# Batched product of a and transposed b, sixteen 512-by-512 matrices

A Trainium2 kernel in Tile, and a series of changes to it. Each change is traced through the code, then its result is given.

The kernel multiplies sixteen 512x512 matrices `a` by the transposes of `b`, two batches (one pair) at a time, over eight pairs. The sync engine loads fp32 inputs into seven `ld` slots and the vector engine casts them to bf16 in `ha` and `hb`. The tensor engine transposes 128x128 blocks into four `tp` PSUM banks, the scalar engine copies the `a` blocks into `ta`, and the vector engine copies the `b` blocks into `tb`. Matmuls then accumulate over four `ko` steps into four `ps` banks, which the scalar engine copies into seven `ob` slots for the stores. Ordering between engines is by hand-placed semaphores: most only count up, while the tensor engine's `take` waits for a count and subtracts it so that its loop body repeats.

## The reference

~~~python
import numpy as np
def setup_inputs():
    batch, m, k, n = 16, 512, 512, 512
    return {
        "a": np.random.randn(batch, m, k).astype(np.float32),
        "b": np.random.randn(batch, n, k).astype(np.float32),
    }
def reference(a: np.ndarray, b: np.ndarray) -> np.ndarray:
    return np.matmul(a, b.transpose(0, 2, 1)).astype(np.float32)
import numpy as _np_drawn
_drawn = setup_inputs
def setup_inputs():
    _np_drawn.random.seed(41569602)
    return _drawn()
~~~

## The kernel

This version passes the check below.

~~~python
from contextlib import ExitStack
import concourse.bass as bass
import concourse.tile as tile
from concourse import bass_utils, mybir
from concourse._compat import with_exitstack
from concourse.masks import make_identity
@with_exitstack
def kernel_body(
    ctx: ExitStack,
    tc: tile.TileContext,
    a: bass.AP,
    b: bass.AP,
    out: bass.AP,
):
    nc = tc.nc
    P = 128
    batch, M, K = a.shape
    _, N, _ = b.shape
    J = M // P
    KO = K // P
    HP = P // 2
    pairs = batch // 2
    f32 = mybir.dt.float32
    bf16 = mybir.dt.bfloat16
    NL = 7
    NO = 7
    ORDER = "LLLLLLLSLLLLSLSSLSLSLLSSSSSSSSS"
    def sbuf(name, shape, dtype):
        return ctx.enter_context(nc.sbuf_tensor(name, shape, dtype))
    def sem(name):
        return tc.alloc_semaphore(name)
    with tc.tile_critical(no_gpsimd_drain=True):
        ident = sbuf("ident", [P, P], bf16)
        ld = [sbuf(f"ld{i}", [P, 2 * J, K], f32) for i in range(NL)]
        ha = sbuf("ha", [P, 2 * J, K], bf16)
        hb = sbuf("hb", [P, 2 * J, K], bf16)
        ta = sbuf("ta", [P, KO, 2 * J * P], bf16)
        tb = sbuf("tb", [P, KO, 2 * J * P], bf16)
        ob = [sbuf(f"ob{i}", [P, J, N], f32) for i in range(NO)]
        tp = ctx.enter_context(nc.psum_tensor("tp", [P, 4, 2 * J, P], bf16))
        ps = ctx.enter_context(nc.psum_tensor("ps", [P, 4, N], f32))
        s_set = sem("s_set")
        s_ld = [sem(f"s_ld{i}") for i in range(NL)]
        s_second = [sem(f"s_second{i}") for i in range(2)]
        s_st = [sem(f"s_st{i}") for i in range(NO)]
        s_half = sem("s_half")
        s_ca = sem("s_ca")
        s_cb = sem("s_cb")
        s_ta = sem("s_ta")
        s_tb = sem("s_tb")
        s_ea = sem("s_ea")
        s_eb = sem("s_eb")
        s_mm = sem("s_mm")
        s_pv = sem("s_pv")
        s_out = sem("s_out")
        nc.gpsimd.memset(ident[:], 0.0).then_inc(s_set, 1)
        nc.gpsimd.wait_ge(s_set, 1)
        nc.gpsimd.affine_select(
            out=ident[:], in_=ident[:], compare_op=mybir.AluOpType.not_equal, fill=1.0,
            base=0, pattern=[[-1, P]], channel_multiplier=1,
        ).then_inc(s_set, 1)
        n_ld, n_st = 0, 1
        for what in ORDER:
            if what == "L":
                u, slot = n_ld // 2, n_ld % NL
                src = (a if n_ld % 2 == 0 else b)[2 * u:2 * u + 2].rearrange(
                    "e (p j) k -> (e p) j k", j=2 * J
                )
                if n_ld >= NL:
                    v = (n_ld - NL) // 2
                    if (n_ld - NL) % 2 == 0:
                        nc.sync.wait_ge(s_half, 2 * v + 2)
                    else:
                        nc.sync.wait_ge(s_tb, KO * v + 1)
                if n_ld < 2:
                    nc.sync.dma_start(
                        ld[slot][:, :J, :], src[:, :J, :]
                    ).then_inc(s_ld[slot], 16)
                    nc.sync.dma_start(
                        ld[slot][:, J:, :], src[:, J:, :]
                    ).then_inc(s_second[slot], 16)
                else:
                    nc.sync.dma_start(ld[slot][:], src).then_inc(s_ld[slot], 16)
                n_ld += 1
            else:
                slot = n_st % NO
                nc.sync.wait_ge(s_out, n_st + 1)
                nc.sync.dma_start(
                    out[n_st].rearrange("(p j) n -> p j n", j=J), ob[slot][:]
                ).then_inc(s_st[slot], 16)
                n_st += 1
        for u in range(pairs):
            for x, (h, s_c) in enumerate(((ha, s_ca), (hb, s_cb))):
                n = 2 * u + x
                nc.vector.wait_ge(s_ld[n % NL], 16 * (n // NL + 1))
                nc.vector.tensor_copy(
                    out=h[:, :J, :], in_=ld[n % NL][:, :J, :]
                ).then_inc(s_half, 1)
                if n < 2:
                    nc.vector.wait_ge(s_second[n], 16)
                nc.vector.tensor_copy(
                    out=h[:, J:, :], in_=ld[n % NL][:, J:, :]
                ).then_inc(s_c, 1)
            for ko in range(KO):
                nc.vector.wait_ge(s_tb, KO * u + ko + 1)
                nc.vector.tensor_copy(
                    out=tb[:, ko, :],
                    in_=tp[:, (2 * ko + 1) % 4].rearrange("k j p -> k (j p)"),
                ).then_inc(s_eb, 1)
        for u in range(pairs):
            for ko in range(KO):
                nc.scalar.wait_ge(s_ta, KO * u + ko + 1)
                for e in range(2):
                    c = nc.scalar.copy(
                        out=ta[:, ko, e * J * P:(e + 1) * J * P].rearrange(
                            "k (j p h) -> k j p h", j=J, h=2
                        ),
                        in_=tp[:, (2 * ko) % 4, :, e * HP:(e + 1) * HP].rearrange(
                            "k (h j) p -> k j p h", h=2
                        ),
                    )
                c.then_inc(s_ea, 1)
            for e in range(2):
                i = 2 * u + e
                if i >= NO:
                    nc.scalar.wait_ge(s_st[i % NO], 16 * (i // NO))
                for j in range(J):
                    nc.scalar.wait_ge(s_mm, J * i + j + 1)
                    c = nc.scalar.copy(
                        out=ob[i % NO][:, j, :].rearrange("m (p j) -> m p j", j=2 * J),
                        in_=ps[:, j, :].rearrange("m (j p) -> m p j", j=2 * J),
                    )
                    if j == J - 1:
                        c.then_inc(s_out, 1)
                    elif e == 0 or j == 0:
                        c.then_inc(s_pv, 1)
                    if i == 1 and j == 0:
                        nc.scalar.wait_ge(s_out, 1)
                        nc.scalar.dma_start(
                            out[0].rearrange("(p j) n -> p j n", j=J), ob[0][:]
                        ).then_inc(s_st[0], 16)
        def take(s, n):
            nc.tensor.wait_ge(s, n).then_inc(s, -n)
        nc.tensor.wait_ge(s_set, 2)
        with nc.Fori(
            0, pairs, engines=[nc.tensor.engine], head_slot={nc.tensor.engine: 24}
        ):
            for ko in range(KO):
                for x, (h, s_c, s_t, s_e) in enumerate(
                    ((ha, s_ca, s_ta, s_ea), (hb, s_cb, s_tb, s_eb))
                ):
                    if ko == 0:
                        take(s_c, 1)
                    if ko >= 2:
                        take(s_e, 1)
                    for j in range(2 * J):
                        t = nc.tensor.transpose(
                            tp[:, (2 * ko + x) % 4, j, :], h[:, j, ko * P:(ko + 1) * P],
                            ident[:],
                        )
                    t.then_inc(s_t, 1)
            take(s_ea, 2)
            take(s_eb, 2)
            for e in range(2):
                for j in range(J):
                    if e == 1:
                        take(s_pv, 1)
                    for ko in range(KO):
                        t = nc.tensor.matmul(
                            ps[:, j, :],
                            ta[:, ko, (e * J + j) * P:(e * J + j + 1) * P],
                            tb[:, ko, :].rearrange("k (j p) -> k j p", j=2 * J)[
                                :, :, e * HP:(e + 1) * HP
                            ],
                            start=(ko == 0),
                            stop=(ko == KO - 1),
                        )
                    t.then_inc(s_mm, 1)
    with tc.tile_critical(no_gpsimd_drain=True):
        for n in range(batch - NO, batch):
            nc.gpsimd.wait_ge(s_st[n % NO], 16 * (n // NO + 1))
_INS = ['a', 'b']
_OUTS = [((16, 512, 512), 'float32')]
def kernel(**inputs):
    import numpy as _np
    import concourse.bacc as _bacc
    import concourse.tile as _tile
    from concourse import mybir as _mybir
    from concourse.bass_utils import run_bass_kernel_spmd as _run
    nc = _bacc.Bacc("TRN2", target_bir_lowering=False, num_devices=1)
    arrays, args = {}, []
    for name in _INS:
        a = _np.ascontiguousarray(inputs[name])
        if a.dtype.kind in "iu":
            a = a.astype(_np.int64)
        arrays[f"in_{name}_dram"] = a
        args.append(nc.dram_tensor(f"in_{name}_dram", a.shape, _mybir.dt.from_np(a.dtype), kind="ExternalInput").ap())
    for i, (shape, dtype) in enumerate(_OUTS):
        dt = _mybir.dt.from_np(_np.dtype(dtype))
        args.append(nc.dram_tensor(f"out_{i}_dram", shape, dt, kind="ExternalOutput").ap())
    with _tile.TileContext(nc) as tc:
        kernel_body(tc, *args)
    r = _run(nc, [arrays], core_ids=[0])
    got = tuple(r.results[0][f"out_{i}_dram"] for i in range(len(_OUTS)))
    return got[0]
~~~

## The check

Each version is built for the chip and then run in the instruction-level simulator with its race detector on. The run must end, and the outputs must be finite and agree with the reference within bounds. A version can fail by a data race (a PSUM bank conflict among them), a semaphore race, a deadlock, NaN or inf, wrong values, a read of memory that it has not written, or a refusal by the build. The simulator fills memory that was never written with NaN and refuses most reads of bytes that still belong to an earlier tile. Tile gives a tile its slot at its first write; tiles of one tag take their slots in the order in which the code first writes them, while other ready work may be reordered; a deadlock over slots is found when the kernel is built.

## Change 1, to the kernel above

~~~diff
--- before.py
+++ after.py
@@ -24,13 +24,14 @@
     bf16 = mybir.dt.bfloat16
     NL = 7
     NO = 7
-    ORDER = "LLLLLLLSLLLLSLSSLSLSLLSSSSSSSSS"
+    ORDER = "LLLLLLSLLSLSSLSLLLSLSSLLSSSSSSSS"
     def sbuf(name, shape, dtype):
         return ctx.enter_context(nc.sbuf_tensor(name, shape, dtype))
     def sem(name):
         return tc.alloc_semaphore(name)
     with tc.tile_critical(no_gpsimd_drain=True):
         ident = sbuf("ident", [P, P], bf16)
+        zero = sbuf("zero", [P, P], f32)
         ld = [sbuf(f"ld{i}", [P, 2 * J, K], f32) for i in range(NL)]
         ha = sbuf("ha", [P, 2 * J, K], bf16)
         hb = sbuf("hb", [P, 2 * J, K], bf16)
@@ -40,8 +41,9 @@
         tp = ctx.enter_context(nc.psum_tensor("tp", [P, 4, 2 * J, P], bf16))
         ps = ctx.enter_context(nc.psum_tensor("ps", [P, 4, N], f32))
         s_set = sem("s_set")
+        s_warm = sem("s_warm")
         s_ld = [sem(f"s_ld{i}") for i in range(NL)]
-        s_second = [sem(f"s_second{i}") for i in range(2)]
+        s_ld0 = sem("s_ld0_second")
         s_st = [sem(f"s_st{i}") for i in range(NO)]
         s_half = sem("s_half")
         s_ca = sem("s_ca")
@@ -59,7 +61,8 @@
             out=ident[:], in_=ident[:], compare_op=mybir.AluOpType.not_equal, fill=1.0,
             base=0, pattern=[[-1, P]], channel_multiplier=1,
         ).then_inc(s_set, 1)
-        n_ld, n_st = 0, 1
+        nc.gpsimd.memset(zero[:], 0.0).then_inc(s_set, 1)
+        n_ld = n_st = 0
         for what in ORDER:
             if what == "L":
                 u, slot = n_ld // 2, n_ld % NL
@@ -72,32 +75,35 @@
                         nc.sync.wait_ge(s_half, 2 * v + 2)
                     else:
                         nc.sync.wait_ge(s_tb, KO * v + 1)
-                if n_ld < 2:
-                    nc.sync.dma_start(
-                        ld[slot][:, :J, :], src[:, :J, :]
-                    ).then_inc(s_ld[slot], 16)
-                    nc.sync.dma_start(
-                        ld[slot][:, J:, :], src[:, J:, :]
-                    ).then_inc(s_second[slot], 16)
+                if n_ld == 0:
+                    nc.sync.dma_start(ld[0][:, :J, :], src[:, :J, :]).then_inc(s_ld[0], 16)
+                    nc.sync.dma_start(ld[0][:, J:, :], src[:, J:, :]).then_inc(s_ld0, 16)
                 else:
                     nc.sync.dma_start(ld[slot][:], src).then_inc(s_ld[slot], 16)
                 n_ld += 1
             else:
                 slot = n_st % NO
+                if n_st == 0:
+                    nc.sync.wait_ge(s_warm, 16)
                 nc.sync.wait_ge(s_out, n_st + 1)
                 nc.sync.dma_start(
                     out[n_st].rearrange("(p j) n -> p j n", j=J), ob[slot][:]
                 ).then_inc(s_st[slot], 16)
                 n_st += 1
+        for n in range(batch - NO, batch):
+            nc.sync.wait_ge(s_st[n % NO], 16 * (n // NO + 1))
         for u in range(pairs):
-            for x, (h, s_c) in enumerate(((ha, s_ca), (hb, s_cb))):
+            for x, (h, s_c, s_t) in enumerate(((ha, s_ca, s_ta), (hb, s_cb, s_tb))):
                 n = 2 * u + x
-                nc.vector.wait_ge(s_ld[n % NL], 16 * (n // NL + 1))
+                landed = 16 * (n // NL + 1)
+                nc.vector.wait_ge(s_ld[n % NL], landed)
+                if u:
+                    nc.vector.wait_ge(s_t, KO * u)
                 nc.vector.tensor_copy(
                     out=h[:, :J, :], in_=ld[n % NL][:, :J, :]
                 ).then_inc(s_half, 1)
-                if n < 2:
-                    nc.vector.wait_ge(s_second[n], 16)
+                if n == 0:
+                    nc.vector.wait_ge(s_ld0, 16)
                 nc.vector.tensor_copy(
                     out=h[:, J:, :], in_=ld[n % NL][:, J:, :]
                 ).then_inc(s_c, 1)
@@ -107,6 +113,11 @@
                     out=tb[:, ko, :],
                     in_=tp[:, (2 * ko + 1) % 4].rearrange("k j p -> k (j p)"),
                 ).then_inc(s_eb, 1)
+        nc.scalar.wait_ge(s_set, 3)
+        nc.scalar.wait_ge(s_ld0, 16)
+        nc.scalar.dma_start(
+            out[0].rearrange("(p j) n -> p j n", j=J)[:, 0, :P], zero[:]
+        ).then_inc(s_warm, 16)
         for u in range(pairs):
             for ko in range(KO):
                 nc.scalar.wait_ge(s_ta, KO * u + ko + 1)
@@ -134,11 +145,6 @@
                         c.then_inc(s_out, 1)
                     elif e == 0 or j == 0:
                         c.then_inc(s_pv, 1)
-                    if i == 1 and j == 0:
-                        nc.scalar.wait_ge(s_out, 1)
-                        nc.scalar.dma_start(
-                            out[0].rearrange("(p j) n -> p j n", j=J), ob[0][:]
-                        ).then_inc(s_st[0], 16)
         def take(s, n):
             nc.tensor.wait_ge(s, n).then_inc(s, -n)
         nc.tensor.wait_ge(s_set, 2)
~~~

This change reorders the loads and stores in `ORDER`, issues every output store from the sync queue, adds a small zero write to `out[0]` under `s_warm`, loads the second input whole, and adds waits on `s_ta` and `s_tb`. Two things are to be checked: whether the zeros land before the store of `ob[0]` begins, and whether every wait in the new `ORDER` can be met.

`nc.gpsimd.memset(zero[:], 0.0).then_inc(s_set, 1)` is the third increment of `s_set`, and the scalar engine issues its write of `zero` after `nc.scalar.wait_ge(s_set, 3)`. That DMA alone adds to `s_warm`. For `n_st == 0` the sync engine waits for `s_warm` at 16 and `s_out` at 1 before it issues the store. The full 16 means that a DMA's data has landed, so the zeros are in place before `ob[0]` overwrites them.

`ORDER` holds 16 loads and 16 stores. Ahead of store 0 stand 6 loads, of store 1 eight, of stores 2 and 3 nine, of store 4 ten, of store 5 thirteen, of 6 and 7 fourteen, of the rest all 16. Store `n` needs loads up to `2 * (n // 2) + 1`, so all are issued. Load `n_ld` waits on pair `v`, whose loads end at or before `n_ld - 6`, and needs no batch past 5 copied out. Batch `i >= NO` needs store `i - 7`, which stands before store `i`. The new waits ask for `KO * u`, exactly what `u` earlier pairs add. Every wait can be met.

Verdict: it passes the check.

Result: the version passed the check.

## Change 2, to the kernel above

~~~diff
--- before.py
+++ after.py
@@ -89,6 +89,10 @@
                     out[n_st].rearrange("(p j) n -> p j n", j=J), ob[slot][:]
                 ).then_inc(s_st[slot], 16)
                 n_st += 1
+        for n in range(batch - NO, batch - 1):
+            nc.sync.wait_ge(s_st[n % NO], 16 * (n // NO + 1))
+        nc.vector.nop().then_inc(s_eb, 2)
+        nc.vector.wait_ge(s_set, 2)
         for u in range(pairs):
             for x, (h, s_c) in enumerate(((ha, s_ca), (hb, s_cb))):
                 n = 2 * u + x
@@ -107,6 +111,7 @@
                     out=tb[:, ko, :],
                     in_=tp[:, (2 * ko + 1) % 4].rearrange("k j p -> k (j p)"),
                 ).then_inc(s_eb, 1)
+        nc.scalar.nop().then_inc(s_ea, 2)
         for u in range(pairs):
             for ko in range(KO):
                 nc.scalar.wait_ge(s_ta, KO * u + ko + 1)
@@ -141,26 +146,23 @@
                         ).then_inc(s_st[0], 16)
         def take(s, n):
             nc.tensor.wait_ge(s, n).then_inc(s, -n)
-        nc.tensor.wait_ge(s_set, 2)
-        with nc.Fori(
-            0, pairs, engines=[nc.tensor.engine], head_slot={nc.tensor.engine: 24}
-        ):
-            for ko in range(KO):
-                for x, (h, s_c, s_t, s_e) in enumerate(
-                    ((ha, s_ca, s_ta, s_ea), (hb, s_cb, s_tb, s_eb))
-                ):
-                    if ko == 0:
-                        take(s_c, 1)
-                    if ko >= 2:
+        pe = nc.tensor.engine
+        with nc.Fori(0, pairs, engines=[pe]):
+            take(s_ca, 1)
+            take(s_cb, 1)
+            with nc.Fori(0, KO // 2, engines=[pe]) as i:
+                for ko in range(2):
+                    for x, (h, s_t, s_e) in enumerate(((ha, s_ta, s_ea), (hb, s_tb, s_eb))):
                         take(s_e, 1)
-                    for j in range(2 * J):
-                        t = nc.tensor.transpose(
-                            tp[:, (2 * ko + x) % 4, j, :], h[:, j, ko * P:(ko + 1) * P],
-                            ident[:],
-                        )
-                    t.then_inc(s_t, 1)
-            take(s_ea, 2)
-            take(s_eb, 2)
+                        for j in range(2 * J):
+                            t = nc.tensor.transpose(
+                                tp[:, 2 * ko + x, j, :],
+                                h[:, j, bass.ds(i * (2 * P) + ko * P, P)],
+                                ident[:],
+                            )
+                        t.then_inc(s_t, 1)
+            nc.tensor.wait_ge(s_ea, 2)
+            nc.tensor.wait_ge(s_eb, 2)
             for e in range(2):
                 for j in range(J):
                     if e == 1:
@@ -177,8 +179,7 @@
                         )
                     t.then_inc(s_mm, 1)
     with tc.tile_critical(no_gpsimd_drain=True):
-        for n in range(batch - NO, batch):
-            nc.gpsimd.wait_ge(s_st[n % NO], 16 * (n // NO + 1))
+        nc.sync.wait_ge(s_st[(batch - 1) % NO], 16 * ((batch - 1) // NO + 1))
 _INS = ['a', 'b']
 _OUTS = [((16, 512, 512), 'float32')]
 def kernel(**inputs):
~~~

This change seeds `s_ea` and `s_eb` with two counts each, puts the transposes in a nested loop with a run-time column slice, and moves the `s_set` wait and the final store waits. Two things are to be checked: whether `s_ea` and `s_eb` at 2 mean that all four evictions of the pair are done, and whether the `bass.ds` slice selects the columns each `tp` bank should hold.

The two `nop` lines start `s_ea` and `s_eb` at 2. Each pair adds 4 to each, and the nested loop takes 4 (two trips of two `ko`), so every pair begins with 2 again. With E evictions of the current pair done, the value after the four takes is E - 2. `nc.tensor.wait_ge(s_ea, 2)` therefore passes only at E = 4, and it subtracts nothing; `s_eb` behaves alike. The third take needs E of 1 and the fourth E of 2, which is when the bank to be rewritten has been copied out.

`bass.ds(i * (2 * P) + ko * P, P)` starts at 0, 128, 256 and 384 over the four steps. The banks `2 * ko + x` are 0, 2, 0, 2 for `ha` and 1, 3, 1, 3 for `hb`. The scalar engine reads `(2 * ko) % 4` and the vector engine `(2 * ko + 1) % 4`, the same sequences, under the matching counts of `s_ta` and `s_tb`. The moved `s_set` wait precedes the casts that raise `s_ca`, so `ident` is complete before any transpose.

Verdict: it passes the check.

Result: the version passed the check.

## Change 3, on top of change 2

~~~diff
--- before.py
+++ after.py
@@ -19,6 +19,7 @@
     J = M // P
     KO = K // P
     HP = P // 2
+    HK = K // 2
     pairs = batch // 2
     f32 = mybir.dt.float32
     bf16 = mybir.dt.bfloat16
@@ -32,8 +33,9 @@
     with tc.tile_critical(no_gpsimd_drain=True):
         ident = sbuf("ident", [P, P], bf16)
         ld = [sbuf(f"ld{i}", [P, 2 * J, K], f32) for i in range(NL)]
-        ha = sbuf("ha", [P, 2 * J, K], bf16)
-        hb = sbuf("hb", [P, 2 * J, K], bf16)
+        ha, wa, hb, wb = (
+            sbuf(name, [P, 2 * J, HK], bf16) for name in ("ha", "wa", "hb", "wb")
+        )
         ta = sbuf("ta", [P, KO, 2 * J * P], bf16)
         tb = sbuf("tb", [P, KO, 2 * J * P], bf16)
         ob = [sbuf(f"ob{i}", [P, J, N], f32) for i in range(NO)]
@@ -43,7 +45,7 @@
         s_ld = [sem(f"s_ld{i}") for i in range(NL)]
         s_second = [sem(f"s_second{i}") for i in range(2)]
         s_st = [sem(f"s_st{i}") for i in range(NO)]
-        s_half = sem("s_half")
+        s_cd = sem("s_cd")
         s_ca = sem("s_ca")
         s_cb = sem("s_cb")
         s_ta = sem("s_ta")
@@ -67,11 +69,7 @@
                     "e (p j) k -> (e p) j k", j=2 * J
                 )
                 if n_ld >= NL:
-                    v = (n_ld - NL) // 2
-                    if (n_ld - NL) % 2 == 0:
-                        nc.sync.wait_ge(s_half, 2 * v + 2)
-                    else:
-                        nc.sync.wait_ge(s_tb, KO * v + 1)
+                    nc.sync.wait_ge(s_cd, n_ld - NL + 1)
                 if n_ld < 2:
                     nc.sync.dma_start(
                         ld[slot][:, :J, :], src[:, :J, :]
@@ -93,23 +91,36 @@
             nc.sync.wait_ge(s_st[n % NO], 16 * (n // NO + 1))
         nc.vector.nop().then_inc(s_eb, 2)
         nc.vector.wait_ge(s_set, 2)
+        both = ((ha, wa, s_ca, s_ta), (hb, wb, s_cb, s_tb))
         for u in range(pairs):
-            for x, (h, s_c) in enumerate(((ha, s_ca), (hb, s_cb))):
+            for x, (h, w, s_c, s_t) in enumerate(both):
                 n = 2 * u + x
+                src = ld[n % NL]
                 nc.vector.wait_ge(s_ld[n % NL], 16 * (n // NL + 1))
-                nc.vector.tensor_copy(
-                    out=h[:, :J, :], in_=ld[n % NL][:, :J, :]
-                ).then_inc(s_half, 1)
-                if n < 2:
+                nc.vector.wait_ge(s_t, KO * u)
+                if n >= 2:
+                    nc.vector.tensor_copy(out=h[:], in_=src[:, :, :HK]).then_inc(s_c, 1)
+                    nc.vector.tensor_copy(out=w[:], in_=src[:, :, HK:]).then_inc(s_cd, 1)
+                else:
+                    nc.vector.tensor_copy(out=h[:, :J, :], in_=src[:, :J, :HK])
+                    nc.vector.tensor_copy(out=w[:, :J, :], in_=src[:, :J, HK:])
                     nc.vector.wait_ge(s_second[n], 16)
-                nc.vector.tensor_copy(
-                    out=h[:, J:, :], in_=ld[n % NL][:, J:, :]
-                ).then_inc(s_c, 1)
+                    nc.vector.tensor_copy(
+                        out=h[:, J:, :], in_=src[:, J:, :HK]
+                    ).then_inc(s_c, 1)
+                    nc.vector.tensor_copy(
+                        out=w[:, J:, :], in_=src[:, J:, HK:]
+                    ).then_inc(s_cd, 1)
             for ko in range(KO):
+                if ko < 2:
+                    h, w, s_c, s_t = both[ko]
+                    nc.vector.wait_ge(s_cd, 2 * u + ko + 1)
+                    nc.vector.wait_ge(s_t, KO * u + 2)
+                    nc.vector.tensor_copy(out=h[:], in_=w[:]).then_inc(s_c, 1)
                 nc.vector.wait_ge(s_tb, KO * u + ko + 1)
                 nc.vector.tensor_copy(
                     out=tb[:, ko, :],
-                    in_=tp[:, (2 * ko + 1) % 4].rearrange("k j p -> k (j p)"),
+                    in_=tp[:, 2 + ko % 2].rearrange("k j p -> k (j p)"),
                 ).then_inc(s_eb, 1)
         nc.scalar.nop().then_inc(s_ea, 2)
         for u in range(pairs):
@@ -120,7 +131,7 @@
                         out=ta[:, ko, e * J * P:(e + 1) * J * P].rearrange(
                             "k (j p h) -> k j p h", j=J, h=2
                         ),
-                        in_=tp[:, (2 * ko) % 4, :, e * HP:(e + 1) * HP].rearrange(
+                        in_=tp[:, ko % 2, :, e * HP:(e + 1) * HP].rearrange(
                             "k (h j) p -> k j p h", h=2
                         ),
                     )
@@ -148,25 +159,24 @@
             nc.tensor.wait_ge(s, n).then_inc(s, -n)
         pe = nc.tensor.engine
         with nc.Fori(0, pairs, engines=[pe]):
-            take(s_ca, 1)
-            take(s_cb, 1)
-            with nc.Fori(0, KO // 2, engines=[pe]) as i:
-                for ko in range(2):
-                    for x, (h, s_t, s_e) in enumerate(((ha, s_ta, s_ea), (hb, s_tb, s_eb))):
+            with nc.Fori(0, 2, engines=[pe]):
+                for x, (h, s_c, s_t, s_e) in enumerate(
+                    ((ha, s_ca, s_ta, s_ea), (hb, s_cb, s_tb, s_eb))
+                ):
+                    take(s_c, 1)
+                    for g in range(2):
                         take(s_e, 1)
                         for j in range(2 * J):
                             t = nc.tensor.transpose(
-                                tp[:, 2 * ko + x, j, :],
-                                h[:, j, bass.ds(i * (2 * P) + ko * P, P)],
-                                ident[:],
+                                tp[:, 2 * x + g, j, :], h[:, j, g * P:(g + 1) * P], ident[:]
                             )
                         t.then_inc(s_t, 1)
             nc.tensor.wait_ge(s_ea, 2)
             nc.tensor.wait_ge(s_eb, 2)
             for e in range(2):
                 for j in range(J):
-                    if e == 1:
-                        take(s_pv, 1)
+                    if e == 1 and j % 2 == 0:
+                        take(s_pv, 2)
                     for ko in range(KO):
                         t = nc.tensor.matmul(
                             ps[:, j, :],
~~~

This change keeps the halves of each converted input in `ha`/`wa` and `hb`/`wb`, refills `ha` and `hb` between transposes, reassigns the `tp` banks and takes `s_pv` in twos. Two things are to be checked: whether each refill of `ha` or `hb` follows the transposes that read its old contents, and whether each `take(s_pv, 2)` covers the `ps` banks written before the next take.

Each pair runs two trips. A trip transposes `ha` into banks 0 and 1, then `hb` into banks 2 and 3, and raises `s_ta` and `s_tb` by 2 each. The refill of `ha` waits for `s_ta` at `KO * u + 2`, and that of `hb` for `s_tb` at the same count, so both blocks of the first trip have been read. Input `n` brings `s_cd` to `n + 1`, so the wait for `2 * u + ko + 1` covers the write of `wa` or `wb`. The refill raises `s_ca` or `s_cb`, which the second trip takes, and the next pair's casts wait for `KO * (u + 1)`. The banks read, `ko % 2` and `2 + ko % 2`, match `2 * x + g`.

Per pair the scalar engine raises `s_pv` after `e` 0, `j` 0, 1 and 2, and after `e` 1, `j` 0. The take at `j` 0 needs two counts, so `ps` banks 0 and 1 are copied out before both are rewritten. The take at `j` 2 needs the fourth count, whose copy follows that of `e` 0, `j` 3 in scalar order; banks 2 and 3 are free. From the tensor engine that copy needs nothing later than the matmul of `j` 0, already issued.

Verdict: it passes the check.

Result: the version passed the check.

## Change 4, to the kernel above

~~~diff
--- before.py
+++ after.py
@@ -89,6 +89,9 @@
                     out[n_st].rearrange("(p j) n -> p j n", j=J), ob[slot][:]
                 ).then_inc(s_st[slot], 16)
                 n_st += 1
+        for n in range(batch - NO, batch - 1):
+            nc.sync.wait_ge(s_st[n % NO], 16 * (n // NO + 1))
+        nc.vector.wait_ge(s_set, 2)
         for u in range(pairs):
             for x, (h, s_c) in enumerate(((ha, s_ca), (hb, s_cb))):
                 n = 2 * u + x
@@ -141,7 +144,6 @@
                         ).then_inc(s_st[0], 16)
         def take(s, n):
             nc.tensor.wait_ge(s, n).then_inc(s, -n)
-        nc.tensor.wait_ge(s_set, 2)
         with nc.Fori(
             0, pairs, engines=[nc.tensor.engine], head_slot={nc.tensor.engine: 24}
         ):
@@ -177,8 +179,7 @@
                         )
                     t.then_inc(s_mm, 1)
     with tc.tile_critical(no_gpsimd_drain=True):
-        for n in range(batch - NO, batch):
-            nc.gpsimd.wait_ge(s_st[n % NO], 16 * (n // NO + 1))
+        nc.sync.wait_ge(s_st[(batch - 1) % NO], 16 * ((batch - 1) // NO + 1))
 _INS = ['a', 'b']
 _OUTS = [((16, 512, 512), 'float32')]
 def kernel(**inputs):
~~~

This change moves the `s_set` wait from the tensor engine to the vector engine and has the sync engine, not gpsimd, wait for the final stores. Two things are to be checked: whether the `s_ca` and `s_cb` waits order the first transpose after `ident` is complete, and whether the sync waits on `s_st` cover each of the last seven stores.

`s_set` reaches 2 when `affine_select` has finished `ident`. The vector engine now waits for that count before its first cast, and only after both halves of `ha` are cast does `s_ca` become 1; `s_cb` follows the same way. The tensor engine's first transpose comes after `take(s_ca, 1)`. The chain from `affine_select` through the vector engine to `take` orders that read of `ident` after its last write. Later transposes follow in the tensor engine's program, and `ident` is never rewritten.

The sync engine issues stores 1 to 15 and then waits for `n` from 9 to 14: 32 on slots 2 to 6 and 48 on slot 0. The closing block waits for 48 on `s_st[1]`. Slot 0 receives batches 0, 7 and 14, batch 0 from the scalar queue, which is 48. Slot 1 receives 1, 8 and 15, also 48. Slots 2 to 6 receive two stores each, 32. Every awaited count is its slot's total, nothing subtracts from `s_st`, and so each of the last seven stores has landed when the waits pass.

Verdict: it passes the check.

Result: the version passed the check.

## Change 5, to the kernel above

~~~diff
--- before.py
+++ after.py
@@ -107,6 +107,7 @@
                     out=tb[:, ko, :],
                     in_=tp[:, (2 * ko + 1) % 4].rearrange("k j p -> k (j p)"),
                 ).then_inc(s_eb, 1)
+        nc.scalar.nop().then_inc(s_ea, 2)
         for u in range(pairs):
             for ko in range(KO):
                 nc.scalar.wait_ge(s_ta, KO * u + ko + 1)
~~~

This change adds a scalar-engine `nop` that raises `s_ea` by 2 before the evictions into `ta` begin, and leaves the tensor engine's takes as they were. Two things are to be checked: whether a `take(s_ea, 1)` still means that the `tp` bank about to be rewritten has been copied out, and whether `take(s_ea, 2)` still means that `ta` is full before the matmuls.

For `ko` 0 the tensor engine transposes `ha` into `tp` bank 0 and raises `s_ta` to 1, which lets the scalar engine make two copies of bank 0 into `ta[:, 0]`; the second raises `s_ea`. At `ko` 2 and `x` 0, `(2 * ko + x) % 4` is bank 0 again, and the one line meant to guard it is `take(s_ea, 1)`. The `nop` waits for nothing and has put `s_ea` at 2, so this take passes with no eviction done.

The transposes of `ha` columns 256 to 383 then write bank 0 with nothing ordering them after the scalar engine's reads of it. The Trainium skill, page "PSUM — Partial Sum Buffer", states that two engines on one bank and quadrant collide and that the hardware does not arbitrate, so a chip is harmed too.

After the seeds are spent at `ko` 2 and 3, `take(s_ea, 2)` passes at two evictions, so `ta[:, 2]` and `ta[:, 3]` are not proven written before the matmuls. That second fault stands after the transposes in the tensor engine's program; the clash on bank 0 is met first.

Verdict: it fails with a data race.

Result: the version failed with a data race.

~~~text
PsumBankConflict: PSUM bank conflict (core 0): PE WRITE(tp) and the earlier Activation READ(tp) both use PSUM bank 0, partitions 0-31, and nothing orders them: the earlier instruction is Activation instruction #2 and engine PE is only synchronized with Activation instructions through #0. Two engines may not access one 2048-byte PSUM bank within the same 32-partition quadrant at the same time, reads included and whether or not their bytes overlap (here partitions 0-127 on Activation and 0-127 on PE): the bank is one single-ported RAM per partition and the hardware does not arbitrate. On trn2 the NEFF runs to completion and NRT reports TRAINIUM_NC_ERROR_TYPE_PSUM_COLLISION (NRT_EXEC_COMPLETED_WITH_ERR, code 1004), a colliding read can return corrupted data and a colliding Activation or DVE write is mostly dropped; measured for every pairing of a PE write, an Activation read or write and a DVE read or write in one block, clean across quadrants and across banks. Order the two with a semaphore wait, or put them on different banks. (neuron-cc's scheduler fences such pairs, in a pass concourse does not run; Tile serializes the accesses to each PSUM bank.)
[cut]
~~~

## Change 6, to the kernel above

~~~diff
--- before.py
+++ after.py
@@ -89,6 +89,10 @@
                     out[n_st].rearrange("(p j) n -> p j n", j=J), ob[slot][:]
                 ).then_inc(s_st[slot], 16)
                 n_st += 1
+        for n in range(batch - NO, batch - 1):
+            nc.sync.wait_ge(s_st[n % NO], 16 * (n // NO + 1))
+        nc.vector.nop().then_inc(s_eb, 2)
+        nc.vector.wait_ge(s_set, 2)
         for u in range(pairs):
             for x, (h, s_c) in enumerate(((ha, s_ca), (hb, s_cb))):
                 n = 2 * u + x
~~~

This change adds sync waits for six late stores, a vector `nop` that raises `s_eb` by 2, and a vector wait on `s_set`, leaving the tensor engine's code as printed. Two things are to be checked: whether `take(s_eb, 2)` means that all of `tb` is written before the matmuls, and whether `take(s_eb, 1)` means that the `tp` bank to be reused has been read.

The `nop` starts `s_eb` at 2, and in the first pair the takes at `ko` 2 and 3 remove 2. With E evictions into `tb` done, `take(s_eb, 2)` sees E and passes at 2, when only `tb[:, 0]` and `tb[:, 1]` are written. The matmuls read all four `ko`, so the count does not mean that `tb` is full. That fault stands behind all the transposes of the pair.

An earlier line breaks before it. For `ko` 0, `hb` goes to `tp` bank 1, and `s_tb` at 1 lets the vector engine copy bank 1 into `tb[:, 0]`. At `ko` 2 and `x` 0 the unseeded `take(s_ea, 1)` is honest, but it speaks only for the scalar engine. At `x` 1, `(2 * ko + x) % 4` is bank 1, and `take(s_eb, 1)` is met by the seed with no eviction done.

The transposes of `hb` columns 256 to 383 thus write bank 1 unordered against the vector engine's read of it. PSUM does not arbitrate between two engines on one bank and quadrant, so this is a collision on a chip as well.

Verdict: it fails with a data race.

Result: the version failed with a data race.

~~~text
PsumBankConflict: PSUM bank conflict (core 0): PE WRITE(tp) and the earlier DVE READ(tp) both use PSUM bank 1, partitions 0-31, and nothing orders them: the earlier instruction is DVE instruction #5 and engine PE is only synchronized with DVE instructions through #4. Two engines may not access one 2048-byte PSUM bank within the same 32-partition quadrant at the same time, reads included and whether or not their bytes overlap (here partitions 0-127 on DVE and 0-127 on PE): the bank is one single-ported RAM per partition and the hardware does not arbitrate. On trn2 the NEFF runs to completion and NRT reports TRAINIUM_NC_ERROR_TYPE_PSUM_COLLISION (NRT_EXEC_COMPLETED_WITH_ERR, code 1004), a colliding read can return corrupted data and a colliding Activation or DVE write is mostly dropped; measured for every pairing of a PE write, an Activation read or write and a DVE read or write in one block, clean across quadrants and across banks. Order the two with a semaphore wait, or put them on different banks. (neuron-cc's scheduler fences such pairs, in a pass concourse does not run; Tile serializes the accesses to each PSUM bank.)
[cut]
~~~

## Change 7, to the kernel above

~~~diff
--- before.py
+++ after.py
@@ -178,7 +178,7 @@
                     t.then_inc(s_mm, 1)
     with tc.tile_critical(no_gpsimd_drain=True):
         for n in range(batch - NO, batch):
-            nc.gpsimd.wait_ge(s_st[n % NO], 16 * (n // NO + 1))
+            nc.sync.wait_ge(s_st[n % NO], 16 * (n // NO + 1))
 _INS = ['a', 'b']
 _OUTS = [((16, 512, 512), 'float32')]
 def kernel(**inputs):
~~~

This change moves the seven closing waits on `s_st` from the gpsimd engine to the sync engine. Two things are to be checked: whether the sync engine issues all of its stores before it reaches these waits, and whether each awaited count equals the total the stores of that `ob` slot add, with the store of `out[0]` from the scalar queue included.

The loop over `ORDER` issues stores 1 to 15 on the sync engine, and the closing block's waits come after that loop in the sync engine's program. A semaphore wait holds the issuing sequencer, and here none of its own stores lies behind one of these waits. The store of `out[0]` is issued by the scalar engine at `i == 1`, after `nc.scalar.wait_ge(s_out, 1)`, and depends on no closing wait. Nothing that feeds the seven counts is held back.

Batches 9 to 13 use slots 2 to 6 and wait for `16 * (1 + 1)`, 32; batches 14 and 15 use slots 0 and 1 and wait for 48. Slots 2 to 6 get two stores each, 32 in all. Slot 1 gets batches 1, 8 and 15, which is 48. Slot 0 gets batch 0 from the scalar queue and batches 7 and 14 from sync, 48 again. No line subtracts from `s_st`, so each wait is reached exactly when the last store of its slot is complete. The tensor engine's own wait on `s_set` is untouched, so `ident` stays ordered.

Verdict: it passes the check.

Result: the version passed the check.

## Change 8, to the kernel above

~~~diff
--- before.py
+++ after.py
@@ -177,8 +177,7 @@
                         )
                     t.then_inc(s_mm, 1)
     with tc.tile_critical(no_gpsimd_drain=True):
-        for n in range(batch - NO, batch):
-            nc.gpsimd.wait_ge(s_st[n % NO], 16 * (n // NO + 1))
+        nc.sync.wait_ge(s_st[(batch - 1) % NO], 16 * ((batch - 1) // NO + 1))
 _INS = ['a', 'b']
 _OUTS = [((16, 512, 512), 'float32')]
 def kernel(**inputs):
~~~

This change replaces the seven closing gpsimd waits on `s_st` with one sync wait for the last store. Two things are to be checked: whether the stores of batches 9 to 14 are known to have landed when the kernel ends, and whether the awaited count on `s_st[(batch - 1) % NO]` is reached only once the store of batch 15 is complete.

No printed wait names the stores of batches 9 to 14: the scalar engine's last slot waits, at `i` 14 and 15, ask for nothing later than batches 7 and 8. All of 9 to 15 are issued by sync in that order, and each has 128 partitions as its slowest dimension on both sides, so each is split over all 16 DMA engines. The Trainium skill, page "DMA: Bandwidth & Descriptors", states that an engine consumes its ring in order and that its semaphore increment lands only after every earlier write from that engine. Sixteen increments from the store of batch 15 therefore stand behind every engine's share of batches 9 to 14, which have landed.

`s_st[1]` receives 16 from each of batches 1, 8 and 15. Before the scalar engine rewrites `ob[1]` for `i` 15 it waits for 32, and the last store is issued only once `s_out` is 16, after that rewrite. The first two stores are therefore complete beforehand, and the step from 32 to the awaited 48 can come only from batch 15. The count is reached when that store is complete.

Verdict: it passes the check.

Result: the version passed the check.

## Change 9, on top of change 3

~~~diff
--- before.py
+++ after.py
@@ -131,7 +131,7 @@
                         out=ta[:, ko, e * J * P:(e + 1) * J * P].rearrange(
                             "k (j p h) -> k j p h", j=J, h=2
                         ),
-                        in_=tp[:, ko % 2, :, e * HP:(e + 1) * HP].rearrange(
+                        in_=tp[:, (2 * ko) % 4, :, e * HP:(e + 1) * HP].rearrange(
                             "k (h j) p -> k j p h", h=2
                         ),
                     )
~~~

This change alters the `tp` bank that the scalar engine copies into `ta` from `ko % 2` to `(2 * ko) % 4`. Two things are to be checked: whether the bank read holds the transposes of `ha` that `s_ta` announced for that `ko`, and whether each increment of `s_ea` releases the bank that the tensor engine rewrites after the matching take.

In the version it starts from, the tensor engine writes `tp[:, 2 * x + g, j, :]`: `ha` blocks go to banks 0 and 1, `hb` blocks to banks 2 and 3. `s_ta` at 1 announces bank 0 and `s_ta` at 2 announces bank 1. The changed copy reads `(2 * ko) % 4`, which is bank 0 for `ko` 0 and bank 2 for `ko` 1. In the first pair the first write of bank 2 stands behind `take(s_cb, 1)`, and `s_cb` rises only after the vector engine has filled `hb` from `ld[1]`, past its wait on `s_second[1]`. The scalar engine waits for none of this: `s_ta` at 2 suffices, with `hb` not yet transposed. The copy for `ko` 1 reads a bank that nothing has written.

The second place fails as well. The increment of `s_ea` after `ko` 1 lets the tensor engine rewrite bank 1 at `g` 1 of the second trip, though bank 1 was never copied out, and `hb` data would stand in `ta[:, 1]`. That rewrite comes later, so the read of unwritten bank 2 is met first.

Verdict: it reads memory that it has not written, or goes out of bounds.

Result: the version read memory that it had not written, or went out of bounds.

~~~text
RuntimeError: Attempt to read data for psum tensor tp (id: 1) accessed memory that's uninitialized
~~~
